# A change to a kernel

A Trainium2 kernel in raw Bass. Each change is traced through the code before it is run; then its result is given, and at the end why.

## The inputs

From the reference program:

~~~python
D_MODEL = 1024
BATCH = 1
SEQ = 512
DEPTH = 1
D_MIX = D_MODEL
D_MLSTM = D_MIX // 2
D_POOL = D_MIX - D_MLSTM
N_MLSTM_HEADS = 4
HEAD_DIM = D_MLSTM // N_MLSTM_HEADS
POOL_WINDOWS = (2, 4, 8, 16)
N_POOL_GROUPS = len(POOL_WINDOWS)
POOL_GROUP_DIM = D_POOL // N_POOL_GROUPS
N_DIRS = 2
N_GATE_COLS = N_DIRS * 2 * N_MLSTM_HEADS
D_IN_PROJ = 4 * D_MLSTM + N_GATE_COLS + D_POOL
D_FF = 4 * D_MODEL
CHUNK = 128
EPS = 1e-6
SSD_EXPAND = 2
D_INNER = SSD_EXPAND * D_MODEL
SSD_HEAD_DIM = 64
SSD_HEADS = D_INNER // SSD_HEAD_DIM
SSD_GROUPS = 4
SSD_HEADS_PER_GROUP = SSD_HEADS // SSD_GROUPS
SSD_STATE = 128
SSD_CONV = 4
SSD_CHUNK = 128
SSD_CONV_DIM = D_INNER + 2 * SSD_GROUPS * SSD_STATE
MLA_HEADS = 16
MLA_Q_LORA = 256
MLA_KV_LORA = 128
MLA_NOPE = 64
MLA_ROPE = 32
MLA_QK_DIM = MLA_NOPE + MLA_ROPE
MLA_V_DIM = 64
MLA_WIDTH = MLA_HEADS * MLA_V_DIM
ROPE_THETA = 10000.0
ATTN_Q_BLOCK = 128
D_FF_2 = 2816
FFN_CONV = 3
NORM_EPS = 1e-6
OFF_Z = D_INNER
def setup_inputs(seed=0):
    out = dict(first_inputs(seed))
    for name, value in second_inputs(seed + 1).items():
        if name != "x":
            out[name + "_2"] = value
    return out
def setup_inputs(seed=0):
    import zlib
    import numpy as np
    out = dict(_drawn_inputs(seed))
    spreads = {}
    factors = {'b_igate': 8.0,
     'g_head': 4.433,
     'norm_mix_g_2': 3.298,
     'conv_ssd_b_2': 4.123,
     'ssd_norm_g_2': 19.63,
     'q_a_norm_g_2': 8.0,
     'kv_a_norm_g_2': 8.0,
     'q_norm_g_2': 8.0,
     'k_norm_g_2': 8.0,
     'gate_b_2': 8.0,
     'norm_ffn_g_2': 11.54,
     'conv_ffn_b_2': 12.9,
     'd_skip_2': 42.096}
    for name, (base, spread) in spreads.items():
        noise = np.random.default_rng([zlib.crc32(name.encode()), seed]).standard_normal(out[name].shape)
        drawn = base * np.exp(spread * noise) if base else spread * noise
        out[name] = __import__('jax').numpy.asarray(drawn.astype(out[name].dtype))
    for name, factor in factors.items():
        out[name] = (out[name] * factor).astype(out[name].dtype)
    return out
~~~

## The kernel

This version passes the check below. Parts that the changes do not touch are left out, as marked.

~~~python
import numpy as np
import concourse.bass as bass
import concourse.mybir as mybir
P = 128
S = 512
D = 1024
KT = D // P
TOK = S // P
EPS = 1e-6
H1, DH = 4, 128
G1 = 36
WINDOWS = (2, 4, 8, 16)
SSD_H, SSD_P, SSD_G, XS_T, BC_T, TAPS = 32, 64, 4, 16, 8, 4
QH, QK, NOPE, ROPE, VD = 16, 96, 64, 32, 64
HU = 8
UP_T, TAPS_F = 22, 3
PAD = 8
SLAB = 16 * P
SLOTS = 3
PHASES = [("u", 2), ("q", 2), ("k", 2), ("v", 2), ("o", 2), ("out", 4), ("ff1a", 8), ("ff2a", 8), ("ff1b", 8),
# ... lines 21 to 31 stand in the diff
SLAB0, SLABS, FREED, PLACE, _freed, _freed_wide = {}, {}, {}, [], 0, 2
for _name, _whole, _first, _n in PLAN:
    SLAB0[_name], SLABS[_name] = len(PLACE), _n
    PLACE += range(STORED[_whole] + _first, STORED[_whole] + _first + _n)
    if _name in WIDE:
        FREED[_name], _freed_wide = _freed_wide, _freed_wide + _n
# ... lines 38 to 43 stand in the diff
                  ("a_log", 1), ("d_skip", 16), ("ssd_g", 16), ("qa_g", 2), ("kva_g", 1),
                  ("gate_b", 16), ("g_ffn2", 8), ("convf_w", 132), ("convf_b", 44)]:
    COLS[_name] = N_COLS
    N_COLS += _n
SH1, SC1, GT1, SH2, SC2, GT2 = (8 * n for n in range(6))
def build(nc, x_d, slabs_d, ada_d, cols_d, gate_w_d, pool_w_d, consts_d, inv_d, rope_d, qkg_d, out_d):
    f32, f32r, bf16 = mybir.dt.float32, mybir.dt.float32r, mybir.dt.bfloat16
    ALU, ACT, AX = mybir.AluOpType, mybir.ActivationFunctionType, mybir.AxisListType
    base = (nc.sbuf_base + 31) // 32 * 32
    K = 1024
    def at(name, shape, dt, offset):
        return nc.alloc_sbuf_tensor_at(name, [P] + shape, dt, offset=base + offset)
    x = at("x", [KT, S], f32, 0)
    raw = at("raw", [SLOTS, SLAB], f32, 16 * K)
    w_lo = at("w_lo", [SLOTS, SLAB], f32r, 16 * K)
    w_hi = at("w_hi", [SLOTS, SLAB], f32r, 40 * K)
    h = at("h", [2 * KT, S], f32r, 64 * K)
    h_hi, h_lo = h[:, 0:KT, :], h[:, KT:, :]
    A = 96 * K
    Z = A + 106 * K
    cols = at("cols", [N_COLS], f32, Z)
    consts = at("consts", [4, P], f32, Z + 1920)
    ident, keep_up, keep_low, causal = (consts[:, n, :] for n in range(4))
# ... lines 67 to 71 left out
    small = at("small", [16], f32, Z + 4224)
    eps, c_act = small[:, 0:1], small[:, 8:16]
# ... lines 74 to 76 left out
    kr_col = at("kr_col", [TOK, ROPE], f32, Z + 5312)
# ... lines 78 to 143 left out
    ys_hi = at("ys_hi", [XS_T, S], f32r, 64 * K)
    ys_lo = at("ys_lo", [XS_T, S], f32r, A)
    mix = at("mix", [8, S], f32, A + 32 * K)
    gm = at("gm", [8, S], f32, A + 88 * K)
# ... lines 148 to 164 stand in the diff
    rs_x_col, rs_col = small[:, 8:8 + TOK], small[:, 12:12 + TOK]
    spill_x = nc.dram_tensor("spill_x", (P, KT, S), f32, kind="Internal").ap()
    p3 = [at(f"p3_{n}", [1280], f32, place) for n, place in enumerate((80 * K, A + 48 * K))]
    pt = [at(f"pt_{n}", [1280], f32, (85, 90)[n] * K) for n in range(2)]
    mx = at("mx", [2, 3, TOK], f32, 95 * K + 768)
    att = at("att", [QH, S], f32r, A + 56 * K)
# ... lines 171 to 178 left out
    banks = [nc.alloc_psum_tensor(f"bank{n}", [P, S], f32) for n in range(8)]
    sems = {}
    def sem(name):
        if name not in sems:
            sems[name] = nc.alloc_semaphore(name)
        return sems[name]
    def col(name, n=0, first=0, rows=P):
        return cols[first:first + rows, bass.ds(COLS[name] + n, 1)]
    class Steps:
        def __init__(self, eng, name):
            self.eng, self.sem, self.n = eng, sem(name), 0
        def __call__(self, ins):
            self.n += 1
            ins.then_inc(self.sem, 1)
            self.eng.wait_ge(self.sem, self.n)
        def tell(self, ins, name, value):
            ins.then_inc(sem(name), 1)
            self.eng.wait_ge(sem(name), value)
# ... lines 197 to 212 left out
    def diagonals(a, back):
        first, wide = (P, a[:, 2 * P:]) if back else (7 * P, a[:, 0:8 * P])
        wide = wide.rearrange("p (r c) -> p r c", r=2)
# ... lines 216 to 222 left out
    def group_square(pair):
        return xbc[:, XS_T + (SSD_G if pair % 4 else 0) + pair // 4, :]
    def score_place(j):
        return ((1, 0), (2, 0), (6, 0), (2, 384))[j]
# ... lines 227 to 232 stand in the diff
        def _(sp):
            sp.dma_start(cols[:], cols_d).then_inc(sem("cols_in"), 16)
            for k in range(0, KT, 4):
                sp.dma_start(x[:, k:k + 4, :], x_d[:, k:k + 4, :]).then_inc(sem("x_in"), 16)
            sp.dma_start(consts[:], consts_d).then_inc(sem("consts_in"), 16)
            sp.dma_start(gw[:], gate_w_d).then_inc(sem("gate_w_in"), 16)
            for n in range(N_SLABS):
                if n == 1:
                    sp.wait_ge(sem("ada_in6"), 16)
                if n == 3:
                    sp.wait_ge(sem("gates_done"), 1)
                    sp.dma_start(pool_w[:], pool_w_d).then_inc(sem("pool_w_in"), 16)
                if n == SLAB0["out"] + 1:
                    sp.wait_ge(sem("ada_used"), 3 * KT)
                    for k in range(0, KT, 4):
                        sp.dma_start(x[:, k:k + 4, :], x_d[:, k:k + 4, :]).then_inc(sem("x_in"), 16)
                if n == SLAB0["xbc"] + 1:
                    sp.wait_ge(sem("bank_free_wide"), FREED["ff2b"] + KT)
# ... lines 251 to 262 stand in the diff
            sp.wait_ge(sem("out_sent"), 16 * KT)
        @block.scalar
        def _(act):
            do = Steps(act, "act_step")
            n_sq, n_root = 0, 0
            def fn(out, in_, f, **kw):
                return act.activation(out, in_, f, **kw)
            def tile_ready(name, t):
                act.wait_ge(sem("tile_done"), 2 * SLAB0[name] + t + 1)
            def free(ins, name, t):
                do.tell(ins, "bank_free", FREED[name] + t + 1)
            def weight_head(n):
# ... lines 275 to 281 stand in the diff
                    if n_sq >= 2:
                        act.wait_ge(sem("sq_used"), n_sq - 1)
                    n_sq += 1
                    do.tell(fn(buf[:, (n_sq - 1) % 2, :], tile, ACT.Square), "sq_ready", n_sq)
# ... lines 286 to 443 left out
            act.wait_ge(sem("bank_free"), FREED["misc"] + 2)
# ... lines 445 to 486 left out
            def half_tanh(pair):
                act.wait_ge(sem("tile_done"), 2 * SLAB0["z"] + pair + 1)
# ... lines 489 to 491 left out
            def exponentials(hd):
# ... lines 493 to 496 left out
                for nth, (j, lo, hi, used) in enumerate(paired(0)):
                    if hd >= 4:
                        act.wait_ge(sem("pv2_done"), TOK * (hd // 2 - 2) + nth + 1)
# ... lines 500 to 526 left out
            for t in range(16):
                tile_ready("gates", t)
                if t >= 12:
                    act.wait_ge(sem("ys_split"), 4 * (t - 11))
                free(fn(mix[:, t, :] if t < 8 else gm[:, t - 8, :], banks[t % 2][:], ACT.Sigmoid, bias=col("gate_b", t)),
                     "gates", t)
                if t % 2:
# ... lines 534 to 572 stand in the diff
                    else:
# ... lines 574 to 593 stand in the diff
                    hd = step
                    if hd >= 2:
                        act.wait_ge(sem("p3_turned"), hd - 1)
                    for i, lo, hi, used in spans(1):
                        act.wait_ge(sem("max_made"), TOK * hd + i + 1)
                        do.tell(fn(p3[hd % 2][:, used:used + hi], banks[i][:, 0:hi], ACT.Exp,
                                   scale=q_scale[:, TOK * (hd // HU) + i, hd % HU:hd % HU + 1],
                                   bias=mx[:, hd % 2, 1, i:i + 1], accum_out=mx[:, hd % 2, 2, i:i + 1]),
                                "p3_made", TOK * hd + i + 1)
                if step:
                    hd = step - 1
                    place = pt[hd % 2]
                    act.wait_ge(sem("p3_turned"), hd + 1)
                    if hd >= 2:
                        act.wait_ge(sem("pv3_done"), hd // 2)
# ... lines 609 to 614 stand in the diff
                if n >= 4:
                    for m in (2 * n - 8, 2 * n - 7):
                        unscaled_head(4, m, u4_hi, col("g_ffn2", m), ("bank_free", FREED["wo"]))
# ... lines 618 to 621 left out
            act.wait_ge(sem("bank_free"), FREED["upa"] + 2)
            for name, pairs, down, rest in (("upa", range(16), "downa", 8), ("upb", range(16, UP_T), "downb", 2)):
                for pair in pairs:
                    if pair:
                        weight_head(SLAB0[name] + pair - pairs[0] + 2)
                        for m in range(2):
# ... lines 628 to 631 left out
                            free(fn(facc[:, m, :], up_banks[pair][m][:], ACT.Identity, scale=col("convf_w", TAPS_F * tile + TAPS_F - 1),
                                    bias=col("convf_b", tile)), name, t)
# ... lines 634 to 638 left out
        def _(dve):
            do = Steps(dve, "dve_step")
            n_root = 0
            def free(ins, name, t, which="bank_free"):
# ... lines 643 to 649 stand in the diff
                return dve.tensor_tensor(lo, src, hi.bitcast(f32), ALU.subtract)
            def inverse_root(buf):
# ... lines 652 to 658 left out
            def add_to_x(name, gate=None, wide=False, total=0, between=None, weighted=None, unscaled=None):
                for m in range(KT):
# ... lines 661 to 663 left out
                    dve.wait_ge(sem("tile_done"), 2 * s + (2 if wide else m % 2 + 1))
                    bank = banks[(2 if wide else 0) + m % 2]
# ... lines 666 to 903 left out
                    dve.wait_ge(sem("bank_free"), FREED[up] + t + 1)
# ... lines 905 to 913 left out
                dve.wait_ge(sem("tile_done"), 2 * SLAB0[name] + 2)
# ... lines 915 to 919 left out
            dve.wait_ge(sem("bank_free"), FREED["misc"] + 4)
# ... lines 921 to 950 left out
            for n in range(XS_T + BC_T):
                dve.wait_ge(sem("bank_free"), FREED["xbc"] + n + 1)
# ... lines 953 to 974 left out
            def gated_pair(pair):
                y = xbc[:, pair, :]
                dve.wait_ge(sem("pv2_done"), TOK * (pair + 1))
# ... lines 978 to 985 left out
            def masked_scores(g):
                for j, lo, hi, used in sorted(paired(0), key=lambda block_row: block_row[0] != 2):
                    bank, first = score_place(j)
# ... lines 989 to 1020 left out
            for g in range(SSD_G):
                dve.wait_ge(sem("group_root"), g + 1)
                do(dve.reciprocal(rs_g[:, g, :], rs_g[:, g, :]))
                for k in range(4 * g, 4 * g + 4):
                    do(dve.scalar_tensor_tensor(zt[:], xbc[:, k, :], col("ssd_g", k), rs_g[:, g, :], ALU.mult, ALU.mult))
                    do.tell(split(ys_hi[:, k, :], ys_lo[:, k, :], zt[:]), "ys_split", k + 1)
# ... lines 1027 to 1033 stand in the diff
            half = ROPE // 2
            cos, sin = rope[:, 0, :, :], rope[:, 1, :, :]
            def gains(keys):
                return (qk_g[:, keys, first:first + half].unsqueeze(1).to_broadcast([P, TOK, half]) for first in (NOPE, NOPE + half))
# ... lines 1038 to 1040 left out
            for keys, table in ((1, k_rope), (0, q_rope)):
# ... lines 1042 to 1046 left out
                if keys:
                    dve.wait_ge(sem("gain_turned"), 1)
                    squared = q_rope[:, 0, :, :]
                    do(dve.tensor_tensor(squared, kr_col[:], kr_col[:], ALU.mult))
                    do(dve.tensor_reduce(k_sum, squared, AX.X, ALU.add))
                    do(dve.tensor_tensor(table[:, 0, :, :], table[:, 0, :, :], kr_col[:], ALU.mult))
# ... lines 1053 to 1118 stand in the diff
                    top, bias = (mx[:, hd % 2, n, i:i + 1] for n in range(2))
                    do(dve.tensor_reduce(top, banks[i][:, 0:hi], AX.X, ALU.max))
                    do.tell(dve.tensor_scalar(bias, top, q_scale[:, TOK * (hd // HU) + i, hd % HU:hd % HU + 1], -1.0,
                                              ALU.mult, ALU.mult), "max_made", TOK * hd + i + 1)
            maxima(0)
            for step in range(QH + 2):
                if step < QH:
                    hd = step
                    for half in range(2):
                        totals = mx[:, hd % 2, 2, 2 * half:2 * half + 2]
                        dve.wait_ge(sem("p3_made"), TOK * hd + 2 * half + 2)
# ... lines 1130 to 1132 left out
                    dve.wait_ge(sem("pv3_done"), pair + 1)
                    do.tell(dve.tensor_copy(ao[:], banks[7][:]), "pair_taken", pair + 1)
                if step + 1 < QH:
# ... lines 1136 to 1141 stand in the diff
                do(dve.tensor_tensor(mix[:, m, :], mix[:, m, :], mt[:], ALU.add))
# ... lines 1143 to 1148 stand in the diff
            modulated(4, lambda k: col("g_ffn2", k), slab=SLAB0["upa"])
            first_tiles("upa", [fpad[:, m, TAPS_F - 1:TAPS_F - 1 + S] for m in range(2)])
            for up, pairs in (("upa", range(16)), ("upb", range(16, UP_T))):
                for pair in pairs:
                    place = pair - pairs[0]
                    if pair:
                        weight_tail(SLAB0[up] + place + 2)
                    for m in range(2):
                        dve.wait_ge(sem("bank_free"), FREED[up] + 2 * place + m + 1)
# ... lines 1158 to 1174 left out
            for m in range(KT):
                dve.wait_ge(sem("tile_done"), 2 * SLAB0["downb"] + m + 1)
# ... lines 1177 to 1181 left out
        def _(pool):
# ... lines 1183 to 1188 left out
            for g, size in enumerate(WINDOWS):
                pool.wait_ge(sem("bank_free"), FREED["u"] + g + 1)
# ... lines 1191 to 1204 left out
            for hd in range(QH):
                for i, lo, hi, used in spans(1):
# ... lines 1207 to 1209 left out
                    pool.tensor_scalar(part, part, total, 1.0, ALU.mult, ALU.mult).then_inc(sem("p3_scaled"), 1)
        @block.tensor
        def _(pe):
            n_sq = 0
            def three(out, w, a, start, stop):
                pe.matmul(out, w[0], a[0], start=start, stop=False)
                pe.matmul(out, w[0], a[1], start=False, stop=False)
                return pe.matmul(out, w[1], a[0], start=False, stop=stop)
            def weights(slab, tile, n=1):
                part = slice(P * tile, P * (tile + n))
                return w_hi[:, slab % SLOTS, part], w_lo[:, slab % SLOTS, part]
            def product(name, hi, lo, kt=KT, slabs=None, stage=None, between=None, made=None):
                wide = name in WIDE
                bank0, which = (2, "bank_free_wide") if wide else (0, "bank_free")
                for n in range(SLABS[name]) if slabs is None else slabs:
                    slab = SLAB0[name] + n
                    if n == 1 and between is not None:
                        between()
                    pe.wait_ge(sem("w_split"), slab + 1)
                    if n == 0 and stage is not None:
                        if FREED[name]:
                            pe.wait_ge(sem("bank_free"), FREED[name])
                        for k in range(KT):
                            pe.wait_ge(sem("h_ready"), KT * (stage - 1) + k + 1)
                            for m in range(2):
                                last = three(banks[m][:], weights(slab, KT * m + k), (hi[:, k, :], lo[:, k, :]), k == 0,
                                             k == KT - 1)
                                if k == KT - 1:
                                    last.then_inc(sem("tile_done"), 1)
                        continue
                    for m in range(1 if wide else 2):
                        t = n if wide else 2 * n + m
                        if FREED[name] + t > 1:
                            pe.wait_ge(sem(which), FREED[name] + t - 1)
                        for k in range(kt):
                            if t == 0 and made is not None:
                                pe.wait_ge(sem(made[0]), made[1] + k + 1)
                            last = three(banks[bank0 + t % 2][:], weights(slab, (16 if wide else KT) * m + k),
                                         (hi[:, k, :], lo[:, k, :]), k == 0, k == kt - 1)
                        last.then_inc(sem("tile_done"), 2 if wide else 1)
# ... lines 1250 to 1260 left out
            def spread(column, name):
                for t in range(TOK):
                    last = pe.matmul(root_bank[:, P * t:P * t + P], column[:, t:t + 1].to_broadcast([P, P]), ident, start=True, stop=True)
                last.then_inc(sem(name), 1)
# ... lines 1265 to 1269 left out
                pe.wait_ge(sem("w_split"), slab + 1)
# ... lines 1271 to 1278 left out
                last.then_inc(sem("tile_done"), 2)
                pe.wait_ge(sem("w_split"), slab + 2)
                pe.wait_ge(sem("bank_free"), FREED[name])
# ... lines 1282 to 1286 left out
                            last.then_inc(sem("tile_done"), 1)
# ... lines 1288 to 1309 left out
                pe.wait_ge(sem("w_split"), slab + 1)
                pe.wait_ge(sem("bank_free"), FREED[name] + t - 1)
                for k in range(KT):
                    last = three(banks[m][:], weights(slab, KT * m + k), (h_hi[:, k, :], h_lo[:, k, :]), k == 0, k == KT - 1)
                last.then_inc(sem("tile_done"), 1)
            def value_tile(name, m):
                slab = SLAB0[name]
                pe.wait_ge(sem("w_split"), slab + 1)
                pe.wait_ge(sem("bank_free"), FREED[name] + m - 1)
# ... lines 1319 to 1323 left out
                last.then_inc(sem("tile_done"), 1)
# ... lines 1325 to 1334 left out
            pe.wait_ge(sem("w_split"), 1)
# ... lines 1336 to 1343 left out
                        last.then_inc(sem("tile_done"), 1)
# ... lines 1345 to 1385 left out
            pe.wait_ge(sem("bank_free"), FREED["v_0"] + 2)
# ... lines 1387 to 1399 left out
                        pe.wait_ge(sem("bank_free"), FREED["k_1"] + 2)
# ... lines 1401 to 1421 left out
                pe.wait_ge(sem("w_split"), slab + 1)
# ... lines 1423 to 1427 left out
                    pe.wait_ge(sem("bank_free"), FREED["out"])
# ... lines 1429 to 1434 left out
                                last.then_inc(sem("tile_done"), 1)
# ... lines 1436 to 1441 left out
                    pe.wait_ge(sem("bank_free"), FREED["out"] + 2 * n + m - 1)
# ... lines 1443 to 1445 left out
                    last.then_inc(sem("tile_done"), 1)
# ... lines 1447 to 1493 left out
            def group_scores(g):
                pe.wait_ge(sem("xbc_ready"), XS_T + SSD_G + g + 1)
                for j, lo, hi, used in sorted(spans(0), key=lambda block_row: block_row[0] != 2):
                    if g == 0 and j == 0:
                        pe.wait_ge(sem("bank_free"), FREED["xbc"] + XS_T + BC_T)
# ... lines 1499 to 1502 left out
                    bank, first = score_place(j)
# ... lines 1504 to 1507 left out
            def z_tile(pair):
                slab, m = SLAB0["z"] + pair // 2, pair % 2
                pe.wait_ge(sem("w_split"), slab + 1)
                if pair:
                    pe.wait_ge(sem("bank_free"), FREED["z"] + pair)
                for k in range(KT):
                    last = three(banks[0][:], weights(slab, KT * m + k), (h3_hi[:, k, :], h3_lo[:, k, :]), k == 0, k == KT - 1)
                last.then_inc(sem("tile_done"), 1)
            def pair_values(pair):
# ... lines 1517 to 1520 left out
                for nth, (j, lo, hi, used) in enumerate(paired(0)):
# ... lines 1522 to 1526 left out
                    last.then_inc(sem("pv2_done"), 1)
# ... lines 1528 to 1548 left out
                group_means([SSD_G - 1])
            group_means(range(SSD_G - 1))
            pe.wait_ge(sem("bank_free"), FREED["gates"])
# ... lines 1552 to 1592 stand in the diff
            pe.wait_ge(sem("heads_ready"), 16)
            def scores(hd):
                for i, lo, hi, used in spans(1):
                    if hd:
                        pe.wait_ge(sem("p3_made"), TOK * (hd - 1) + i + 1)
# ... lines 1598 to 1600 left out
            def turn_probabilities(hd):
                if hd:
                    pe.wait_ge(sem("pt_made"), hd)
                for i, lo, hi, used in spans(1):
                    pe.wait_ge(sem("p3_scaled"), TOK * hd + i + 1)
                    for j in range(i + 1):
                        bank, first = ((4, 0), (5, 0), (6, 0), (5, 384))[j]
# ... lines 1608 to 1621 left out
            for step in range(QH + 2):
                if step < QH:
                    scores(step)
                if step >= 3 and step % 2:
# ... lines 1626 to 1632 stand in the diff
                total_square(3)
            product_from_unscaled("upa", (u4_hi, u4_lo), (h_hi, h_lo), 4, third_total)
            pe.wait_ge(sem("root_copied"), 2)
            for t in range(4, 2 * SLABS["upa"]):
                slab, m = SLAB0["upa"] + t // 2, t % 2
                pe.wait_ge(sem("w_split"), slab + 1)
                if t >= 6:
                    pe.wait_ge(sem("bank_free"), FREED["upa"] + t - 5)
                for k in range(KT):
                    last = three(up_banks[t // 2][m][:], weights(slab, KT * m + k), (h_hi[:, k, :], h_lo[:, k, :]), k == 0, k == KT - 1)
                last.then_inc(sem("tile_done"), 1)
# ... lines 1644 to 1646 left out
def kernel(**inputs):
# ... lines 1648 to 1674 left out
    uq = np.zeros((2, P, SLAB), w_in.dtype)
    uq[:, :, 0:1536] = one["w_uq_2"].reshape(2, P, 2, 768).transpose(2, 1, 0, 3).reshape(2, P, 1536)
    ukv = np.zeros((2, P, SLAB), w_in.dtype)
# ... lines 1678 to 1701 left out
               "g_final": tiles(f["g_final"]), "g_mix2": tiles(one["norm_mix_g_2"]),
# ... lines 1703 to 1710 left out
    at = np.arange(P)
# ... lines 1712 to 1730 left out
~~~

## The check

Each version is built for the chip and then run in the instruction-level simulator with its race detector on. The run must end, and the outputs must be finite and agree with the reference within bounds. A version can fail by a data race, a semaphore race, a deadlock, NaN or inf, wrong values, a read of memory that it has not written, or a refusal by the build. The simulator fills memory that was never written with NaN and refuses most reads of bytes that still belong to an earlier tile.

## Change 1, to the kernel above

~~~diff
--- before.py
+++ after.py
@@ -21,11 +21,17 @@
           ("ff2b", 8), ("misc", 2), ("xbc", 12), ("z", 8), ("gates", 8), ("ssd", 8), ("ukv", 2), ("uq", 2),
           ("mla", 4), ("wo", 4), ("upa", 16), ("downa", 8), ("upb", 6), ("downb", 4)]
 PLAN = [("q_0", "q", 0, 1), ("k_0", "k", 0, 1), ("v_0", "v", 0, 1), ("q_1", "q", 1, 1), ("k_1", "k", 1, 1), ("v_1", "v", 1, 1),
-        ("u", "u", 0, 2), ("o", "o", 0, 2)] + [(_name, _name, 0, _n) for _name, _n in PHASES[5:]]
+        ("u", "u", 0, 2), ("o", "o", 0, 2)]
+for _name, _n in PHASES[5:]:
+    if _name == "ssd":
+        PLAN += [("ssd_a", "ssd", 0, 2), ("uq_0", "uq", 0, 1), ("ssd_b", "ssd", 2, 2), ("uq_1", "uq", 1, 1), ("ssd_c", "ssd", 4, 4),
+                 ("ukv", "ukv", 0, 1)]
+    elif _name not in ("ukv", "uq"):
+        PLAN.append((_name, _name, 0, _n))
 BESIDE = [[("q_1", 1)], [("k_1", 0), ("k_1", 1)], [("v_1", 0)], [("v_1", 1)],
           [("u", 0), ("u", 1)], [("u", 2), ("u", 3)], [("o", 0), ("o", 1)], [("o", 2), ("o", 3)]]
-WIDE = ("ff2a", "ff2b", "ssd", "downa")
-OWN_BANKS = ("uq", "ukv")
+WIDE = ("ff2a", "ff2b", "ssd_a", "ssd_b", "ssd_c", "downa")
+OWN_BANKS = ("uq_0", "uq_1", "ukv")
 STORED, _stored = {}, 0
 for _name, _n in PHASES:
     STORED[_name], _stored = _stored, _stored + _n
@@ -38,6 +44,8 @@
     elif _name not in OWN_BANKS:
         FREED[_name], _freed = _freed, _freed + 2 * _n
 N_SLABS = len(PLACE)
+SSD_AT = [SLAB0[_name] + _n for _name in ("ssd_a", "ssd_b", "ssd_c") for _n in range(SLABS[_name])]
+UQ_AT, UKV_AT, UQ_COLS = (SLAB0["uq_0"], SLAB0["uq_1"]), SLAB0["ukv"], 1536
 COLS, N_COLS = {}, 0
 for _name, _n in [("c", 8), ("b_ada", 48), ("g_mix", 8), ("gate_bias", 1), ("g_head", 4), ("pool_scale", 4),
                   ("g_ffn", 8), ("g_final", 8), ("g_mix2", 8), ("conv_w", 96), ("conv_b", 24), ("dt_bias", 1),
@@ -148,17 +156,17 @@
     q2 = at("q2", [QH, S], f32, A + 56 * K)
     k2 = at("k2", [QH, S], f32, A)
     v2 = at("v2", [TOK, QH * VD], f32, 64 * K)
-    qn_hi = at("qn_hi", [3, S], f32r, A + 76 * K)
-    qn_lo = at("qn_lo", [3, S], f32r, A + 82 * K)
+    qn_hi = at("qn_hi", [3, S], f32r, 0)
+    qn_lo = at("qn_lo", [3, S], f32r, 6 * K)
     tt = [at(f"tt_{n}", [HU, QK], f32, place) for n, place in enumerate((A + 48 * K, A + 51 * K, 80 * K))]
-    tsq = at("tsq", [2, HU, QK], f32, 83 * K)
+    tsq = [at(f"tsq_{n}", [HU, QK], f32, place) for n, place in enumerate((12 * K, 83 * K))]
     turned = at("turned", [HU, ROPE], f32, A + 54 * K)
     q_rope = at("q_rope", [2, TOK, ROPE], f32, A + 55 * K)
     k_rope = at("k_rope", [2, TOK, ROPE], f32, A + 54 * K)
-    stat = at("stat", [2, 3, HU], f32, 95 * K + 512)
-    q_sum = at("q_sum", [2 * TOK, HU], f32, 92 * K)
-    q_root = at("q_root", [2 * TOK, HU], f32, 92 * K + 256)
-    q_scale = at("q_scale", [2 * TOK, HU], f32, 95 * K)
+    q_sum = at("q_sum", [2 * TOK, HU], f32, 15 * K)
+    q_root = at("q_root", [2 * TOK, HU], f32, 15 * K + 256)
+    q_scale = at("q_scale", [2 * TOK, HU], f32, 15 * K + 512)
+    stat = at("stat", [2, 3, HU], f32, 15 * K + 768)
     k_sum = small[:, 4:8]
     nope_gain = gain[0:QK, 0:1]
     eps_squared = small[:, 4:5]
@@ -227,6 +235,16 @@
     first_banks, root_bank = [banks[n] for n in (4, 5)], banks[6]
     up_banks = [(first_banks, banks[0:2], banks[6:8])[n % 3] for n in range(SLABS["upa"])] + [banks[0:2]] * SLABS["upb"]
     near_banks, far_banks = [banks[n] for n in (5, 7)], [banks[n] for n in (3, 4)]
+    unit_banks = [(banks[0], banks[1]), (banks[4], banks[5])]
+    def turned_banks(n):
+        return banks[6:8] if n < 8 or n % 2 == 0 else banks[2:4]
+    def unit_product(eng, n):
+        if n % 4 == 3 and n != 11:
+            eng.wait_ge(sem("tile_done"), 2 * (UQ_AT + (UKV_AT,))[min(n // 4, 2)] + 2)
+        else:
+            eng.wait_ge(sem("unit_done"), n + 1 - (n > 3) - (n > 7))
+    def width(n):
+        return UQ_COLS if n in UQ_AT else SLAB
     block = nc.Block()
     with block:
         @block.sync
@@ -251,12 +269,18 @@
                     sp.dma_start(spill_x, x[:]).then_inc(sem("x_spilled"), 16)
                 if n >= SLOTS:
                     sp.wait_ge(sem("tile_done"), 2 * (n - SLOTS) + 2)
-                if n in (SLAB0["gates"] + 4, SLAB0["gates"] + 5):
-                    sp.wait_ge(sem("pv2_done"), TOK * XS_T)
+                if n == SLAB0["mla"] + 3:
+                    sp.wait_ge(sem("p3_made"), TOK * QH)
                     sp.wait_ge(sem("x_spilled"), 16)
-                    part = slice(4 * (n - SLAB0["gates"] - 4), 4 * (n - SLAB0["gates"] - 3))
-                    sp.dma_start(x[:, part, :], spill_x[:, part, :]).then_inc(sem("x_back"), 16)
-                sp.dma_start(raw[:, n % SLOTS, :], slabs_d[PLACE[n], :, :]).then_inc(sem(f"raw_in{n % SLOTS}"), 16)
+                    for k in range(0, KT, 4):
+                        sp.dma_start(x[:, k:k + 4, :], spill_x[:, k:k + 4, :]).then_inc(sem("x_back"), 16)
+                if n == UKV_AT:
+                    sp.dma_start(raw[:, n % SLOTS, :].rearrange("p (c e) -> p c e", c=2),
+                                 slabs_d[PLACE[n]:PLACE[n] + 2, :, 0:SLAB // 2].rearrange("c p e -> p c e"))\
+                      .then_inc(sem(f"raw_in{n % SLOTS}"), 16)
+                else:
+                    sp.dma_start(raw[:, n % SLOTS, 0:width(n)], slabs_d[PLACE[n], :, 0:width(n)])\
+                      .then_inc(sem(f"raw_in{n % SLOTS}"), 16)
             for m in range(KT):
                 sp.wait_ge(sem("x_final"), m + 1)
                 sp.dma_start(out_d[:, m, :], x[:, m, :]).then_inc(sem("out_sent"), 16)
@@ -275,7 +299,7 @@
                 act.wait_ge(sem(f"raw_in{n % SLOTS}"), 16 * (n // SLOTS) + 16)
                 if n >= SLOTS:
                     act.wait_ge(sem("tile_done"), 2 * (n - SLOTS) + 2)
-                do.tell(fn(w_hi[:, n % SLOTS, :], raw[:, n % SLOTS, :], ACT.Copy), "w_head", n + 1)
+                do.tell(fn(w_hi[:, n % SLOTS, 0:width(n)], raw[:, n % SLOTS, 0:width(n)], ACT.Copy), "w_head", n + 1)
             def squares(tiles, buf):
                 nonlocal n_sq
                 for tile in tiles:
@@ -534,39 +558,36 @@
                     weight_head(SLAB0["gates"] + t // 2 + 2)
             act.dma_start(rope[:], rope_d).then_inc(sem("rope_in"), 16)
             act.dma_start(qk_g[:], qkg_d).then_inc(sem("rope_in"), 16)
-            for n in range(8):
-                if n == 2:
-                    act.wait_ge(sem("gain_turned"), 1)
-                    do.tell(fn(nope_gain[0:NOPE, :], banks[5][0:NOPE, 0:1], ACT.Copy), "gain_ready", 1)
-                weight_head(SLAB0["ssd"] + n + 2)
-            def unit_in(n):
-                queries, c, tok = n // 8, n // 4 % 2, n % 4
-                if n % 2:
-                    act.wait_ge(sem("tile_done"), 2 * (SLAB0["ukv"] + n // 4) + n % 4 // 2 + 1)
-                else:
-                    act.wait_ge(sem("unit_done"), n // 2 + 1)
-                first, second = banks[2 * (n % 2)], banks[2 * (n % 2) + 1]
-                nope = first[:].rearrange("p (h e) -> p h e", h=HU)
+            weight_head(SSD_AT[1] + 1)
+            act.wait_ge(sem("gain_turned"), 1)
+            do.tell(fn(nope_gain[0:NOPE, :], banks[5][0:NOPE, 0:1], ACT.Copy), "gain_ready", 1)
+            weight_head(SSD_AT[1] + 2)
+            def by_head(bank, columns):
+                return bank[:, 0:HU * columns].rearrange("p (h e) -> p h e", h=HU)
+            def query_in(n):
+                unit_product(act, n)
+                first, second = unit_banks[n % 2]
                 if n >= 2:
-                    act.wait_ge(sem("unit_summed"), n - 1)
-                if queries:
-                    act.wait_ge(sem("heads_turned"), n - 2)
-                    do.tell(fn(tt[n % 3][:, :, 0:NOPE], nope, ACT.Copy), "unit_taken", n + 1)
-                    do(fn(tsq[:, n % 2, :, 0:NOPE], nope, ACT.Square))
-                    do.tell(fn(tsq[:, n % 2, :, NOPE:QK], second[:, 0:HU * ROPE].rearrange("p (h e) -> p h e", h=HU), ACT.Square),
-                            "unit_squared", n + 1)
-                else:
-                    do.tell(fn(tsq[:, n % 2, :, 0:NOPE], nope, ACT.Square), "unit_squared", n + 1)
-                    do.tell(fn(v2[:, tok, S * c:S * c + S], second[:], ACT.Copy), "unit_taken", n + 1)
-                if n % 4 == 3:
-                    weight_head(SLAB0["ukv"] + n // 4 + 2)
+                    act.wait_ge(sem("heads_turned"), n - 1)
+                do.tell(fn(tt[n % 2][:, :, 0:NOPE], by_head(first, NOPE), ACT.Copy), "unit_taken", n + 1)
+                if n:
+                    act.wait_ge(sem("unit_summed"), n)
+                do(fn(tsq[0][:, :, 0:NOPE], by_head(first, NOPE), ACT.Square))
+                do.tell(fn(tsq[0][:, :, NOPE:QK], by_head(second, ROPE), ACT.Square), "unit_squared", n + 1)
+            def key_squares(n):
+                unit_product(act, n)
+                act.wait_ge(sem("unit_summed"), 8 if n < 10 else n - 1)
+                do.tell(fn(tsq[n % 2][:, :, 0:NOPE], by_head(unit_banks[n % 2][0], NOPE), ACT.Square), "unit_squared", n + 1)
+            def value_in(n):
+                c, tok = n // 4 - 2, n % 4
+                do.tell(fn(v2[:, tok, S * c:S * c + S], unit_banks[n % 2][1][:], ACT.Copy), "unit_taken", n + 1)
             def unit_out(n):
-                queries, c, tok = n // 8, n // 4 % 2, n % 4
+                queries, c, tok = n < 8, n // 4 % 2, n % 4
                 act.wait_ge(sem("heads_turned"), n + 1)
                 for half in range(2):
                     h0 = 8 * c + 4 * half
                     ins = fn((q2 if queries else k2)[0:QK, h0:h0 + 4, P * tok:P * tok + P],
-                             banks[4 + 2 * (n % 2) + half][0:QK, :].rearrange("p (h t) -> p h t", h=4), ACT.Copy,
+                             turned_banks(n)[half][0:QK, :].rearrange("p (h t) -> p h t", h=4), ACT.Copy,
                              scale=nope_gain if queries else 1.0)
                     if half:
                         do.tell(ins, "heads_ready", n + 1)
@@ -574,20 +595,40 @@
                         do(ins)
             def unit_root(n):
                 act.wait_ge(sem("unit_summed"), n + 1)
-                do.tell(fn(stat[:, n % 2, 1, :], stat[:, n % 2, 0, :], ACT.Sqrt, scale=1.0 / QK, bias=eps), "unit_root", n + 1)
-            act.wait_ge(sem("mix_made"), 8)
-            unit_in(0)
-            unit_root(0)
-            unit_in(1)
-            for n in range(16):
-                if n:
+                do.tell(fn(stat[:, n % 2, 1, :], stat[:, n % 2, 0, :], ACT.Sqrt, scale=1.0 / QK, bias=eps), "unit_root", n - 7)
+            for first, slab in ((0, SSD_AT[3]), (4, SSD_AT[5])):
+                query_in(first)
+                query_in(first + 1)
+                unit_out(first)
+                weight_head(slab)
+                query_in(first + 2)
+                unit_out(first + 1)
+                query_in(first + 3)
+                unit_out(first + 2)
+                weight_head(slab + 1)
+                unit_out(first + 3)
+                if first:
+                    act.wait_ge(sem("unit_summed"), 8)
+                    do.tell(fn(q_root[:], q_sum[:], ACT.Sqrt, scale=1.0 / QK, bias=eps), "q_root", 1)
+                weight_head(slab + 2)
+            weight_head(UKV_AT)
+            weight_head(SLAB0["mla"])
+            key_squares(8)
+            unit_root(8)
+            act.wait_ge(sem("tile_done"), 2 * SSD_AT[7] + 2)
+            value_in(8)
+            key_squares(9)
+            value_in(9)
+            for n in range(8, 16):
+                if n > 8:
                     unit_out(n - 1)
-                if n + 1 < 8:
+                if n + 1 < 16:
                     unit_root(n + 1)
                 if n + 2 < 16:
-                    unit_in(n + 2)
-            act.wait_ge(sem("unit_summed"), 16)
-            do.tell(fn(q_root[:], q_sum[:], ACT.Sqrt, scale=1.0 / QK, bias=eps), "q_root", 1)
+                    key_squares(n + 2)
+                    value_in(n + 2)
+                if n == 14:
+                    do(fn(small[:, 3:4], small[:, 0:1], ACT.Exp))
             unit_out(15)
             for step in range(QH + 1):
                 if step < QH:
@@ -609,6 +650,7 @@
                     do(fn(place[:, 0:S], banks[4][:], ACT.Copy))
                     do(fn(place[:, S:2 * S], banks[5][:], ACT.Copy))
                     do.tell(fn(place[:, 2 * S:], banks[6][:, 0:256], ACT.Copy), "pt_made", hd + 1)
+            weight_head(SLAB0["mla"] + 1)
             do(fn(small[:, 3:4], small[:, 0:1], ACT.Sqrt))
             for n in range(8):
                 weight_head(SLAB0["mla"] + n + 2)
@@ -643,7 +685,8 @@
                 do.tell(ins, which, FREED[name] + t + 1)
             def weight_tail(n):
                 dve.wait_ge(sem("w_head"), n + 1)
-                do.tell(dve.tensor_tensor(w_lo[:, n % SLOTS, :], raw[:, n % SLOTS, :], w_hi[:, n % SLOTS, :].bitcast(f32),
+                part = slice(0, width(n))
+                do.tell(dve.tensor_tensor(w_lo[:, n % SLOTS, part], raw[:, n % SLOTS, part], w_hi[:, n % SLOTS, part].bitcast(f32),
                                           ALU.subtract), "w_split", n + 1)
             def split(hi, lo, src):
                 do(dve.tensor_copy(hi, src))
@@ -1027,7 +1070,6 @@
                 weight_tail(SLAB0["gates"] + g + 2)
             for n in range(SSD_G, 8):
                 weight_tail(SLAB0["gates"] + n + 2)
-            dve.wait_ge(sem("bank_free"), FREED["gates"] + 16)
             for k in (2, 0, 1):
                 do.tell(split(qn_hi[:, k, :], qn_lo[:, k, :], qa[:, k, :]), "qn_made", 1 + (k + 1) % 3)
             dve.wait_ge(sem("rope_in"), 32)
@@ -1053,66 +1095,67 @@
                     do(dve.tensor_tensor(table[:, 1, :, 0:half], table[:, 1, :, 0:half], kr_col[:, :, half:], ALU.mult))
                     do(dve.tensor_tensor(table[:, 1, :, half:], table[:, 1, :, half:], kr_col[:, :, 0:half], ALU.mult))
                     do(dve.tensor_tensor(kr_col[:], table[:, 0, :, :], table[:, 1, :, :], ALU.add))
-            for m in range(8):
-                dve.wait_ge(sem("tile_done"), 2 * (SLAB0["ssd"] + m) + 2)
+            def mixed_ssd(m):
+                dve.wait_ge(sem("tile_done"), 2 * SSD_AT[m] + 2)
                 do.tell(dve.tensor_tensor(mix[:, m, :], mix[:, m, :], banks[2 + m % 2][:], ALU.mult), "bank_free_wide",
-                        FREED["ssd"] + m + 1)
-                do.tell(dve.tensor_copy(small[:, 2:3], small[:, 0:1]), "mix_made", m + 1)
-                weight_tail(SLAB0["ssd"] + m + 2)
-                if m == 5:
-                    dve.wait_ge(sem("x_back"), 32)
-                    dve.wait_ge(sem("x_root_spread"), 1)
-                if m in (5, 6):
-                    for k in range(4 * m - 20, 4 * m - 16):
-                        ins = dve.scalar_tensor_tensor(x[:, k, :], x[:, k, :], col("g_final", k), root_bank[:], ALU.mult, ALU.mult)
-                        if k < KT - 1:
-                            do(ins)
-                        else:
-                            do.tell(ins, "x_scaled", 1)
+                        FREED["ssd_a"] + m + 1)
             def unit_sums(n):
-                queries, c, tok = n // 8, n // 4 % 2, n % 4
+                tok = n % 4
                 dve.wait_ge(sem("unit_squared"), n + 1)
-                if queries:
-                    do.tell(dve.tensor_reduce(q_sum[:, TOK * c + tok, :], tsq[:, n % 2, :, :], AX.X, ALU.add), "unit_summed", n + 1)
+                if n < 8:
+                    do.tell(dve.tensor_reduce(q_sum[:, n, :], tsq[0][:], AX.X, ALU.add), "unit_summed", n + 1)
                 else:
-                    do(dve.tensor_reduce(stat[:, n % 2, 0, :], tsq[:, n % 2, :, 0:NOPE], AX.X, ALU.add))
+                    do(dve.tensor_reduce(stat[:, n % 2, 0, :], tsq[n % 2][:, :, 0:NOPE], AX.X, ALU.add))
                     do.tell(dve.tensor_scalar(stat[:, n % 2, 0, :], stat[:, n % 2, 0, :], k_sum[:, tok:tok + 1], None, ALU.add),
                             "unit_summed", n + 1)
             def keys_scaled(n):
-                tok, scale = n % 4, stat[:, n % 2, 2, :]
-                dve.wait_ge(sem("unit_root"), n + 1)
+                tok, scale, place = n % 4, stat[:, n % 2, 2, :], tt[(n - 8) % 3]
+                dve.wait_ge(sem("unit_root"), n - 7)
                 do(dve.reciprocal(scale, stat[:, n % 2, 1, :]))
-                if n >= 3:
-                    dve.wait_ge(sem("heads_turned"), n - 2)
-                do(dve.tensor_tensor(tt[n % 3][:, :, 0:NOPE], banks[2 * (n % 2)][:].rearrange("p (h e) -> p h e", h=HU),
+                dve.wait_ge(sem("heads_turned"), 8 if n < 11 else n - 2)
+                do(dve.tensor_tensor(place[:, :, 0:NOPE], unit_banks[n % 2][0][:].rearrange("p (h e) -> p h e", h=HU),
                                      scale.unsqueeze(2).to_broadcast([P, HU, NOPE]), ALU.mult))
-                do.tell(dve.tensor_tensor(tt[n % 3][:, :, NOPE:QK], kr_col[:, tok, :].unsqueeze(1).to_broadcast([P, HU, ROPE]),
+                do.tell(dve.tensor_tensor(place[:, :, NOPE:QK], kr_col[:, tok, :].unsqueeze(1).to_broadcast([P, HU, ROPE]),
                                           scale.unsqueeze(2).to_broadcast([P, HU, ROPE]), ALU.mult), "heads_scaled", n + 1)
             def queries_roped(n):
                 tok = n % 4
-                dve.wait_ge(sem("tile_done" if n % 2 else "unit_done"),
-                            2 * (SLAB0["ukv"] + n // 4) + n % 4 // 2 + 1 if n % 2 else n // 2 + 1)
-                dve.wait_ge(sem("heads_turned"), n - 2)
-                raw_rope = banks[2 * (n % 2) + 1][:, 0:HU * ROPE].rearrange("p (h e) -> p h e", h=HU)
-                place = tt[n % 3][:, :, NOPE:QK]
+                dve.wait_ge(sem("unit_squared"), n + 1)
+                if n >= 2:
+                    dve.wait_ge(sem("heads_turned"), n - 1)
+                raw_rope = unit_banks[n % 2][1][:, 0:HU * ROPE].rearrange("p (h e) -> p h e", h=HU)
+                place = tt[n % 2][:, :, NOPE:QK]
                 along, across = (q_rope[:, s, tok, :].unsqueeze(1).to_broadcast([P, HU, ROPE]) for s in range(2))
                 do(dve.tensor_tensor(place, raw_rope, along, ALU.mult))
                 do(dve.tensor_tensor(turned[:, :, 0:half], raw_rope[:, :, half:], across[:, :, 0:half], ALU.mult))
                 do(dve.tensor_tensor(turned[:, :, half:], raw_rope[:, :, 0:half], across[:, :, half:], ALU.mult))
                 do.tell(dve.tensor_tensor(place, place, turned[:], ALU.add), "heads_scaled", n + 1)
-            unit_sums(0)
-            for n in range(16):
-                if n < 8:
-                    keys_scaled(n)
-                else:
+            mixed_ssd(0)
+            weight_tail(SSD_AT[1] + 1)
+            weight_tail(SSD_AT[1] + 2)
+            mixed_ssd(1)
+            for first, slab in ((0, SSD_AT[3]), (4, SSD_AT[5])):
+                for n in range(first, first + 4):
                     queries_roped(n)
+                    unit_sums(n)
+                    if n == first + 1:
+                        weight_tail(slab)
+                mixed_ssd(2 + first // 2)
+                weight_tail(slab + 1)
+                weight_tail(slab + 2)
+                mixed_ssd(3 + first // 2)
+            dve.wait_ge(sem("q_root"), 1)
+            do(dve.reciprocal(q_root[:], q_root[:]))
+            do(dve.tensor_scalar(q_scale[:], q_root[:], QK ** -0.5, None, ALU.mult))
+            weight_tail(UKV_AT)
+            mixed_ssd(6)
+            weight_tail(SLAB0["mla"])
+            unit_sums(8)
+            for n in range(8, 16):
+                keys_scaled(n)
+                if n == 8:
+                    mixed_ssd(7)
                 if n + 1 < 16:
                     unit_sums(n + 1)
-                if n % 4 == 2:
-                    weight_tail(SLAB0["ukv"] + n // 4 + 2)
-            dve.wait_ge(sem("q_root"), 1)
-            do(dve.reciprocal(q_root[:], q_root[:]))
-            do.tell(dve.tensor_scalar(q_scale[:], q_root[:], QK ** -0.5, None, ALU.mult), "q_scaled", 1)
             def maxima(hd):
                 for i, lo, hi, used in spans(1):
                     dve.wait_ge(sem("s3_done"), TOK * hd + i + 1)
@@ -1136,6 +1179,7 @@
                     maxima(step + 1)
                 if pair is not None:
                     do.tell(split(att[:, 2 * pair, :], att[:, 2 * pair + 1, :], ao[:]), "att_made", pair + 1)
+            weight_tail(SLAB0["mla"] + 1)
             for m in range(8):
                 dve.wait_ge(sem("tile_done"), 2 * SLAB0["mla"] + m + 1)
                 free(dve.tensor_tensor(mt[:], gm[:, m, :], banks[m % 2][:], ALU.mult), "mla", m)
@@ -1143,6 +1187,12 @@
                 do.tell(split(mm_hi[:, m, :], mm_lo[:, m, :], mix[:, m, :]), "mm_made", m + 1)
                 if m % 2:
                     weight_tail(SLAB0["mla"] + m // 2 + 2)
+                if m == 4:
+                    dve.wait_ge(sem("x_back"), 32)
+                    dve.wait_ge(sem("x_root_spread"), 1)
+                if m in (4, 5, 6, 7):
+                    for k in range(2 * m - 8, 2 * m - 6):
+                        do(dve.scalar_tensor_tensor(x[:, k, :], x[:, k, :], col("g_final", k), root_bank[:], ALU.mult, ALU.mult))
             do.tell(dve.memset(mean[:], 1.0 / D), "mean_set", 2)
             do(dve.memset(fpad[:], 0.0))
             add_to_x("wo", total=3, unscaled=(4, u4_hi, u4_lo, lambda m: col("g_ffn2", m)))
@@ -1552,41 +1602,67 @@
             product("gates", h3_hi, h3_lo, between=last_means)
             def gain_turn():
                 pe.wait_ge(sem("gain_made"), 1)
-                pe.transpose(banks[5][0:QK, 0:P], q_rope[:, 0, 0:QK // ROPE, :].rearrange("p a e -> p (a e)"), ident)                  .then_inc(sem("gain_turned"), 1)
-                spread(rs_x_col, "x_root_spread")
-            product("ssd", ys_hi, ys_lo, 16, between=gain_turn, made=("ys_split", 0))
-            pe.wait_ge(sem("bank_free"), FREED["gates"] + 16)
-            pe.wait_ge(sem("bank_free_wide"), FREED["ssd"] + 8)
-            pe.wait_ge(sem("x_scaled"), 1)
+                pe.transpose(banks[5][0:QK, 0:P], q_rope[:, 0, 0:QK // ROPE, :].rearrange("p a e -> p (a e)"), ident)\
+                  .then_inc(sem("gain_turned"), 1)
             def unit(n):
-                queries, tok, slot = n // 8, slice(P * (n % 4), P * (n % 4) + P), (SLAB0["ukv"] + n // 4) % SLOTS
-                pe.wait_ge(sem("w_split"), SLAB0["ukv"] + n // 4 + 1)
+                queries, tok, c = n < 8, slice(P * (n % 4), P * (n % 4) + P), n // 4 % 2
+                slab = UQ_AT[c] if queries else UKV_AT
+                slot = slab % SLOTS
+                pe.wait_ge(sem("w_split"), slab + 1)
                 pe.wait_ge(sem("qn_made"), 3 if queries else 1)
-                if n >= 2:
+                if n == 0:
+                    pe.wait_ge(sem("bank_free"), FREED["gates"] + 16)
+                elif n == 1:
+                    pe.wait_ge(sem("gain_ready"), 1)
+                else:
                     pe.wait_ge(sem("unit_squared"), n - 1)
                     pe.wait_ge(sem("unit_taken"), n - 1)
                     pe.wait_ge(sem("heads_scaled"), n - 1)
                 kt, wide = (2, QK) if queries else (1, NOPE + VD)
                 def columns(w, k, lo, hi):
-                    return w[:, slot, HU * wide * k:HU * wide * (k + 1)].rearrange("p (h e) -> p h e", h=HU)[:, :, lo:hi]
+                    at_k = k if queries else c
+                    return w[:, slot, HU * wide * at_k:HU * wide * (at_k + 1)].rearrange("p (h e) -> p h e", h=HU)[:, :, lo:hi]
                 for half, (lo, hi) in enumerate(((0, NOPE), (NOPE, wide))):
                     for k in range(kt):
                         kk = k if queries else 2
-                        last = three(banks[2 * (n % 2) + half][:, 0:HU * (hi - lo)], (qn_hi[:, kk, tok], qn_lo[:, kk, tok]),
+                        last = three(unit_banks[n % 2][half][:, 0:HU * (hi - lo)], (qn_hi[:, kk, tok], qn_lo[:, kk, tok]),
                                      (columns(w_hi, k, lo, hi), columns(w_lo, k, lo, hi)), k == 0, k == kt - 1)
-                last.then_inc(sem("tile_done" if n % 2 else "unit_done"), 1)
+                if n % 4 == 3 and n != 11:
+                    last.then_inc(sem("tile_done"), 2)
+                else:
+                    last.then_inc(sem("unit_done"), 1)
             def turn_heads(n):
                 pe.wait_ge(sem("heads_scaled"), n + 1)
-                pe.wait_ge(sem("unit_taken"), n + 1)
-                if n >= 2:
-                    pe.wait_ge(sem("heads_ready"), n - 1)
+                if n < 8:
+                    pe.wait_ge(sem("unit_taken"), n + 1)
+                if n == 9:
+                    pe.wait_ge(sem("bank_free_wide"), FREED["ssd_a"] + 8)
+                elif n:
+                    pe.wait_ge(sem("heads_ready"), n if n < 9 else n - 1)
                 for hh in range(HU):
-                    last = pe.transpose(banks[4 + 2 * (n % 2) + hh // 4][0:QK, P * (hh % 4):P * (hh % 4) + P],
-                                        tt[n % 3][:, hh, :], ident)
+                    last = pe.transpose(turned_banks(n)[hh // 4][0:QK, P * (hh % 4):P * (hh % 4) + P],
+                                        tt[n % 2 if n < 8 else (n - 8) % 3][:, hh, :], ident)
                 last.then_inc(sem("heads_turned"), 1)
-            for n in range(2):
-                unit(n)
-            for n in range(16):
+            for t in range(8):
+                pe.wait_ge(sem("w_split"), SSD_AT[t] + 1)
+                pe.wait_ge(sem("bank_free_wide"), FREED["ssd_a"] + t - 1)
+                if t == 1:
+                    gain_turn()
+                for k in range(16):
+                    if t == 0:
+                        pe.wait_ge(sem("ys_split"), k + 1)
+                    last = three(banks[2 + t % 2][:], weights(SSD_AT[t], k), (ys_hi[:, k, :], ys_lo[:, k, :]), k == 0, k == 15)
+                    if k == 15:
+                        last.then_inc(sem("tile_done"), 2)
+                    if t in (2, 4) and k % 3 == 0 and k < 15:
+                        n = 2 * (t - 2) + k // 3
+                        if k < 12:
+                            unit(n)
+                        if k:
+                            turn_heads(n - 1)
+                    if t == 7 and k in (10, 13):
+                        unit(8 + k // 13)
+            for n in range(8, 16):
                 if n + 2 < 16:
                     unit(n + 2)
                 turn_heads(n)
@@ -1626,7 +1702,9 @@
                     weighted_values((step - 3) // 2)
                 if 1 <= step <= QH:
                     turn_probabilities(step - 1)
-            product("mla", att[:, 0:16:2, :], att[:, 1:16:2, :], made=("att_made", 0))
+            def spread_x_root():
+                spread(rs_x_col, "x_root_spread")
+            product("mla", att[:, 0:16:2, :], att[:, 1:16:2, :], between=spread_x_root, made=("att_made", 0))
             product("wo", mm_hi, mm_lo, made=("mm_made", 0))
             def third_total():
                 pe.wait_ge(sem("mean_set"), 2)
~~~

### Trace

1. The diff, in order.
- PLAN: `ssd` becomes `ssd_a` (2 slabs), `ssd_b` (2), `ssd_c` (4), with `uq_0`, `uq_1` between and `ukv` as one slab after; WIDE and OWN_BANKS follow.
- SSD_AT, UQ_AT, UKV_AT, UQ_COLS are new.
- `qn_hi`, `qn_lo`, `tsq_0`, `q_sum`, `q_root`, `q_scale`, `stat` move into bytes 0 to 16K, the bytes of `x`; `tsq_1` is at 83K.
- Unit banks are (0,1) and (4,5); turned banks are 6:8, or 2:4 for odd n from 9.
- SP: `x` returns at slab `mla`+3; the uq and ukv loads change width.
- ACT, DVE: query units run among the ssd tiles, then key units; `x` is scaled in the mla loop.
- PE: units and head turns are issued inside ssd tiles 2, 4 and 7; the x-root spread moves into `mla`.

2. Numbering. Let s = SLAB0["ssd_a"] = gates+8. SSD_AT = s, s+1, s+3, s+4, s+6..s+9; UQ_AT = (s+2, s+5); UKV_AT = s+10; mla = s+11. Does `tile_done` still reach 2*slab+2 in slab order? PE order: tiles 0 and 1; in tile 2, unit 3 at k=9 adds 2 (slab s+2) before k=15 adds 2 (s+3); tile 3; unit 7 then tile 4; tiles 5, 6, 7; unit 15 (s+10). It does. `unit_done`: units 0,1,2,4,5,6,8 give 1 to 7, and the wait for n=8 is 8+1-1-1=7. For n=11 it is 10, for n=14 it is 13. All match.

3. Wide counts. FREED for `ssd_a` is F, and the three parts add 8. Tile t waits F+t-1; `mixed_ssd(m)` tells F+m+1. Tile 2 needs F+1, the freeing of tile 0 in the same bank 2. This closes.

4. Slab loading. `width` is 1536 for uq, and the host fills `uq[:, :, 0:1536]` as two k blocks of 768; `columns` reads 768*k. For ukv one DMA takes 1024 columns of two stored slabs, and `columns` reads 1024*c. The partition is dim 0 of the SBUF side. Head, tail and load use the same widths, so no unwritten column is read.

5. Is there a cycle in the weight stream? ACT heads: s+2 (needs s-1), `gain_turned`, s+3 (needs tile 0), s+4 (tile 1), s+5 (unit 3), s+6 (tile 2), s+7 (tile 3), s+8 (unit 7), s+9 (tile 4), s+10 (tile 5), s+11 (tile 6). DVE tails come in the same order. PE tile 1 issues `gain_turn` after w_split s+2, already given by the gates loop's last tail, gates+9 = s+1. DVE waits `gain_turned` before `mixed_ssd(0)`; tile 1 needs only F. No cycle.

6. First units by hand. Tile 2, k=0: unit 0 into banks 0,1. k=3: unit 1 into 4,5 after `gain_ready`, then `turn_heads(0)`. ACT `query_in(0)` tells squared 1; DVE `queries_roped(0)` tells scaled 1 and sums. `query_in(1)` waits summed 1, then `unit_out(0)` waits turned 1. k=6: unit 2 waits squared, taken, scaled 1; `turn_heads(1)` waits ready 1, from `unit_out(0)`. `query_in(2)` needs turned 1 and summed 2. k=9: unit 3 is issued before `turn_heads(2)`, so `query_in(3)` can start; `turn_heads(2)` waits ready 2 from `unit_out(1)`, which stands before `query_in(3)`. k=12: `turn_heads(3)`. Tile 4 repeats with 4 to 7. No cycle.

7. Banks. ACT and DVE both read the second unit bank; DVE waits `unit_squared` n+1, the last ACT read of a query unit. For keys DVE reads the first bank after `unit_root`, behind the square, and `value_in` alone reads the second. The PSUM rule in the Trainium skill, which forbids two engines in one bank and quadrant, is kept. Bank 6 or 7 is rewritten after ready n; turn 9 into 2,3 waits F+8; turn 10 waits ready 9, turn 11 ready 10. The interleaved accumulations lie in different banks, so a start in one does not clear another.

8. Key phase. Unit 8 (tile 7, k=10) needs w_split s+11, the tail of UKV_AT, which DVE issues before `mixed_ssd(6)`. Unit 9 waits counts of 8, all from query unit 7. `unit_root(8)` waits summed 9; DVE reaches `unit_sums(8)` without needing tile 7. `keys_scaled(8)` waits unit_root 1 = 8-7. Then `mixed_ssd(7)` and `unit_sums(9)`. Middle trip n=10: unit 12 waits 11 of each; `keys_scaled(10)` gives scaled 11, which unit 12 gets since `unit_root(10)` was issued at n=9. Last: unit 15 waits 14 of each, and `unit_out(15)` gives ready 16.

9. Are bytes overwritten while ssd still reads `ys_hi` (64K to 96K) and `ys_lo` (A to A+32K)? `v2` at 64K and `tsq_1` at 83K come after ACT's wait on SSD_AT[7]; `tt_2` at 80K is first written at n=10, after `mixed_ssd(7)`; `k2` at A follows turn 8, after tile 7. `tt_0`, `tt_1` at A+48K to A+54K lie beyond `mix`. `q2` (A+56K to A+88K) stops before `gm`; unit 0 waits for all gates, so earlier reads by that product are over. `turned` shares A+54K with `k_rope`, finished earlier on DVE.

10. The x region. The removed wait on gates+16 before the `qn` split raises a question: who still uses 0 to 16K? DVE's previous instruction is the tail of gates+9, which waits the head ACT issues after sigmoid 15. Thus all gates and ACT work is done, and `ys_split` follows `pv2_done`. Sizes: qn 0 to 12K, `tsq_0` 12K to 15K, sums 256 bytes each at 15K, +256, +512, `stat` 192 bytes at +768. No overlap.

11. Return of `x`. SP waits p3_made 64, so every Exp has read `q_scale`, and DVE's reads precede through `max_made`. It also waits mla slab 0. DVE waits x_back 32 at m=4; SP needs only mla slab 0 and attention, so no cycle. Both DMAs are awaited together at their full count. The spread into bank 6 follows att_made 8, whose chain of values comes after the last `pt_made`. DVE reads bank 6 and finishes before `mean_set` 2.

12. Reuse in `tt` and `tsq`: query n writes `tt[n%2]` after turned n-1 and `tsq[0]` after summed n; keys rotate three places, n=11 waiting turned 9. Removed signals `q_scaled`, `x_scaled`, `mix_made` have no printed waiter left; lines left out could hold one. `rs_x_col` must survive attention; printed lines write only `small[:, 3:4]` there.

13. Weighing: no fault stands. The riskiest access is the reload of `x` over `q_scale`, closed by `sp.wait_ge(sem("p3_made"), TOK * QH)`; next is `tsq_1` over `ys_hi`, closed by ACT's wait on `2 * SSD_AT[7] + 2`. The forecast is a pass, with the remaining doubt in unprinted lines.

Verdict before the run: it passes the check (chance of passing: 82 in 100).

### Result

The version passed the check. It also gave the right result on a Trainium2 chip.

## Why change 1 passed

A near version failed with a data race:

~~~text
PsumBankConflict: PSUM bank conflict (core 0): Activation READ(bank1) and the earlier DVE READ(bank1) both use PSUM bank 1, partitions 0-31, and nothing orders them: the earlier instruction is DVE instruction #806 and engine Activation is only synchronized with DVE instructions through #802.
Prior Instruction I-5463 : DVE TensorTensor wait:S[dve_step]>=344 out=[dt.float32@turned_166_set+16:[[256, 128], [32, 8], [1, 16]]] in=[dt.float32@bank1_set:[[512, 128], [32, 8], [1, 16]], dt.float32@q_rope_167_set+144:[[256, 128], [0, 8], [1, 16]]] op=AluOpType.mult  update:S[dve_step]++1
[cut]
~~~

From that version to this one:

~~~diff
--- before.py
+++ after.py
@@ -1120,5 +1120,5 @@
             def queries_roped(n):
                 tok = n % 4
-                unit_product(dve, n)
+                dve.wait_ge(sem("unit_squared"), n + 1)
                 if n >= 2:
                     dve.wait_ge(sem("heads_turned"), n - 1)
~~~

The riskiest place is the query unit: ACT and DVE both read the unit's second bank. `query_in` reads it in the `ACT.Square` that tells `unit_squared`. `queries_roped` reads the same bank as `raw_rope`. The line `dve.wait_ge(sem("unit_squared"), n + 1)` puts every DVE read after ACT's last read. PE refills the bank in unit n+2, after `unit_squared`, `unit_taken` and `heads_scaled` have reached n+1.

The near version had `unit_product(dve, n)` there, so for this unit's second bank both engines waited for PE's product, and no wait ordered their two reads against each other. Its message fits: the DVE instruction writes `turned_166_set+16` and reads `bank1_set`, which is the second-half `turned` multiply. The offset 144 into `q_rope` is 128+16, so `tok` is 0, and bank 1 belongs to even units: n is 0 or 4. The Activation read is likely the Square of `second`; the message does not name its instruction.

The message states the deciding rule: two engines reading one bank and partition group must be ordered. The PSUM page agrees, and says that a ScalarE read against a VectorE read raises a collision on trn2.

For keys the clash is absent: DVE takes the first bank after `unit_root`, behind the square, and `value_in` alone takes the second.

The trace in hindsight. The forecast was right. Step 7 decided it: it names the shared second bank and the `unit_squared` n+1 wait, the exact line whose absence failed in the near version. The last step ranked the reload of `x` and `tsq_1` as riskier, while the near version failed at the shared bank. The pass settles the doubts of step 12, about removed signals with an unseen waiter and `rs_x_col` surviving attention. Step 11's "comes after the last `pt_made`" rests on left-out lines, as does any user of bytes 0 to 16K outside the printed lines in step 10; the passing run shows no fault in either.

To carry over. When a change interleaves work so that two engines read the same PSUM bank, check for a wait between the two readers; a shared wait on the producer's semaphore orders neither against the other, even for reads.
